# A change to a kernel

A Trainium2 kernel in Tile. Each change is traced through the code before it is run; then its result is given, and at the end why.

## The inputs

From the reference program:

~~~python
D_MODEL = 2048
BATCH = 1
SEQ = 256
DEPTH = 2
N_MIXERS = 2
HEAD_DIM = 128
ROPE_THETA = 10000.0
NORM_EPS = 1e-6
D_FF = 4 * D_MODEL
Q_BLOCK = 128
NEG = -1e30
BIG = 1e30
NSA_HEADS = D_MODEL // HEAD_DIM
NSA_KV_HEADS = 4
NSA_GROUP = NSA_HEADS // NSA_KV_HEADS
CMP_BLOCK = 32
CMP_STRIDE = 16
CMP_HIDDEN = 2 * HEAD_DIM
SLC_BLOCK = 64
SLC_TOPN = 16
SLC_QCHUNK = 64
WIN = 512
NSA_IN = NSA_HEADS * HEAD_DIM + 6 * NSA_KV_HEADS * HEAD_DIM + 3 * NSA_HEADS
DIFF_HEADS = D_MODEL // (2 * HEAD_DIM)
DIFF_IN = 3 * DIFF_HEADS * 2 * HEAD_DIM
kernel_name = "hybrid_nsa_diffattn_sqrelu_adaln"
_drawn_inputs = setup_inputs
def setup_inputs(seed: int = 0) -> dict:
    key = jax.random.key(seed)
    ks = jax.random.split(key, 24)
    f32 = jnp.float32
    D, L = D_MODEL, DEPTH
    n_nsa = (DEPTH + 1) // 2
    n_diff = DEPTH // 2
    def nrm(k, shape, s):
        return jax.random.normal(k, shape, f32) * s
    x = nrm(ks[0], (BATCH, SEQ, D), 1.0)
    c = nrm(ks[1], (BATCH, D), 1.0)
    positions = (jax.random.randint(ks[2], (BATCH, 1), 0, 1024, dtype=jnp.int32)
                 + jnp.arange(SEQ, dtype=jnp.int32)[None, :])
    return {
        "x": x,
        "c": c,
        "positions": positions,
        "ada_w": nrm(ks[3], (L, D, 6 * D), 0.5 * D ** -0.5),
        "ada_b": nrm(ks[4], (L, 6 * D), 0.01),
        "attn_norm_g": 1.0 + nrm(ks[5], (L, D), 0.02),
        "mlp_norm_g": 1.0 + nrm(ks[6], (L, D), 0.02),
        "mlp_w1": nrm(ks[7], (L, D, D_FF), D ** -0.5),
        "mlp_w2": nrm(ks[8], (L, D_FF, D), D_FF ** -0.5),
        "nsa_w_in": nrm(ks[9], (n_nsa, D, NSA_IN), D ** -0.5),
        "nsa_w_out": nrm(ks[10], (n_nsa, NSA_HEADS * HEAD_DIM, D), (NSA_HEADS * HEAD_DIM) ** -0.5),
        "nsa_q_norm": 1.0 + nrm(ks[11], (n_nsa, HEAD_DIM), 0.02),
        "nsa_k_norm": 1.0 + nrm(ks[12], (n_nsa, 3, HEAD_DIM), 0.02),
        "nsa_cmp_pos": nrm(ks[13], (n_nsa, 2, CMP_BLOCK, HEAD_DIM), 0.1),
        "nsa_cmp_w1": nrm(ks[14], (n_nsa, 2, CMP_BLOCK, HEAD_DIM, CMP_HIDDEN), (CMP_BLOCK * HEAD_DIM) ** -0.5),
        "nsa_cmp_w2": nrm(ks[15], (n_nsa, 2, CMP_HIDDEN, HEAD_DIM), CMP_HIDDEN ** -0.5),
        "diff_w_in": nrm(ks[16], (n_diff, D, DIFF_IN), D ** -0.5),
        "diff_w_out": nrm(ks[17], (n_diff, DIFF_HEADS * 2 * HEAD_DIM, D), (DIFF_HEADS * 2 * HEAD_DIM) ** -0.5),
        "diff_q_norm": 1.0 + nrm(ks[18], (n_diff, HEAD_DIM), 0.02),
        "diff_k_norm": 1.0 + nrm(ks[19], (n_diff, HEAD_DIM), 0.02),
        "diff_lambda": nrm(ks[20], (n_diff, 4, HEAD_DIM), 0.1),
        "diff_sub_norm": 1.0 + nrm(ks[21], (n_diff, 2 * HEAD_DIM), 0.02),
    }
def setup_inputs(seed=0):
    import zlib
    import numpy as np
    out = dict(_drawn_inputs(seed))
    spreads = {}
    factors = {'attn_norm_g': 8.0,
     'mlp_norm_g': 4.423,
     'nsa_q_norm': 8.0,
     'nsa_k_norm': 8.0,
     'nsa_cmp_pos': 6.113,
     'diff_q_norm': 8.0,
     'diff_k_norm': 8.0,
     'diff_sub_norm': 8.0}
    for name, (base, spread) in spreads.items():
        noise = np.random.default_rng([zlib.crc32(name.encode()), seed]).standard_normal(out[name].shape)
        drawn = base * np.exp(spread * noise) if base else spread * noise
        out[name] = __import__('jax').numpy.asarray(drawn.astype(out[name].dtype))
    for name, factor in factors.items():
        out[name] = (out[name] * factor).astype(out[name].dtype)
    return out
~~~

## The kernel

This version passes the check below.

~~~python
import math
from contextlib import ExitStack
import numpy as np
import concourse.bacc as bacc
import concourse.bass as bass
import concourse.tile as tile
from concourse import mybir
from concourse.bass_utils import run_bass_kernel_spmd
F32 = mybir.dt.float32
F32R = mybir.dt.float32r
BF16 = mybir.dt.bfloat16
I32 = mybir.dt.int32
AF = mybir.ActivationFunctionType
ALU = mybir.AluOpType
PSUM = bass.MemoryType.PSUM
P = 128
T = 256
TT = T // P
D = 2048
KT = D // P
DFF = 8192
DEPTH = 2
HP_OFF = 0
DH = 128
HALF = DH // 2
EPS = 1e-6
THETA = 10000.0
NEG = -1e30
HEADS = 16
GROUPS = 4
CMP_BLOCK = 32
CMP_STRIDE = 16
NCMP = (T - CMP_BLOCK) // CMP_STRIDE + 1
LAM_INIT = 0.8 - 0.6 * math.exp(-0.3 * 1)
GATE_PAD = 128
WS_COLS = 3 * 512 + GATE_PAD
NVEC = 6 * KT
SM_C = 0
SM_B = SM_C + KT
SM_AG = SM_B + DEPTH * NVEC
SM_MG = SM_AG + DEPTH * KT
SM_POS = SM_MG + DEPTH * KT
SM_SUB = SM_POS + 2 * CMP_BLOCK
SM_N = SM_SUB + 2
ROW_Q, ROW_KC, ROW_KS, ROW_KW, ROW_DQ, ROW_DK, ROW_LAM = 0, 1, 2, 3, 4, 5, 6
CO_ID, CO_INV, CO_RM, CO_M0 = 0, 128, 192, 193
CO_N = CO_M0 + 288
def build(nc, a):
    with tile.TileContext(nc) as tc, ExitStack() as ctx:
        emit(ctx, tc, nc, a)
def emit(ctx, tc, nc, a):
    pool = lambda name, **kw: ctx.enter_context(tc.tile_pool(name=name, **kw))
    cst = pool("cst", bufs=1)
    xp = pool("xp", bufs=1)
    actp = pool("actp", bufs=8)
    rawp = pool("rawp", bufs=5)
    adap = pool("adap", bufs=3)
    whp = pool("whp", bufs=3)
    wlp = pool("wlp", bufs=3)
    kvp = pool("kvp", bufs=1)
    sm = pool("sm", bufs=2)
    wkp = pool("wkp", bufs=1)
    mmp = pool("mmp", bufs=4, space=PSUM)
    sdp = pool("sdp", bufs=4, space=PSUM)
    V, S, G, TE = nc.vector, nc.scalar, nc.gpsimd, nc.tensor
    def act(out, in_, func=AF.Copy, **kw):
        S.activation(out=out, in_=in_, func=func, **kw)
    def tt(out, in0, in1, op):
        V.tensor_tensor(out=out, in0=in0, in1=in1, op=op)
    def stt(out, in0, scalar, in1, op0, op1, **kw):
        V.scalar_tensor_tensor(out, in0, scalar, in1, op0=op0, op1=op1, **kw)
    def ts(out, in0, s1, s2, op0, op1=None):
        if op1 is None:
            V.tensor_scalar(out, in0, s1, None, op0=op0)
        else:
            V.tensor_scalar(out, in0, s1, s2, op0=op0, op1=op1)
    def sd(name):
        return sdp.tile([P, 512], F32, tag="sd", name=name)
    smallT = cst.tile([P, SM_N], F32, name="smallT")
    nc.scalar.dma_start(smallT, a["smallT"])
    co = cst.tile([P, CO_M0], F32, name="co")
    nc.scalar.dma_start(co, a["consts"][:, :CO_M0])
    posi = cst.tile([P, 3], I32, name="posi")
    nc.scalar.dma_start(posi, a["posT"])
    xT = xp.tile([P, KT, T], F32, name="xT")
    for q in range(4):
        nc.scalar.dma_start(xT[:, q * 4:(q + 1) * 4, :], a["xT"][:, q * 4:(q + 1) * 4, :])
    ident = co[:, CO_ID:CO_ID + P]
    ones = cst.tile([P, P], F32, name="ones")
    V.memset(ones, 1.0)
    nhalf = cst.tile([P, 8], F32, name="nhalf")
    V.memset(nhalf, -0.5)
    maskb = cst.tile([P, 288], BF16, name="maskb")
    with tc.tile_pool(name="mkp", bufs=1) as mkp:
        mk = mkp.tile([P, 288], F32, name="mk")
        nc.scalar.dma_start(mk, a["consts"][:, CO_M0:CO_N])
        V.tensor_copy(maskb, mk)
    identb = cst.tile([P, P], BF16, name="identb")
    V.tensor_copy(identb, ident)
    mask0 = maskb[:, 0:272]
    maskA = maskb[:, 272:288]
    causal = maskb[:, 0:P]
    rowmask = co[:16, CO_RM:CO_RM + 1]
    cbc = cst.tile([P, D], F32, name="cbc")
    cs = cst.tile([P, KT], F32, name="cs")
    cT = smallT[:, SM_C:SM_C + KT]
    act(cs, cT, AF.Exp, scale=-1.0)
    ts(cs, cs, 1.0, None, ALU.add)
    V.reciprocal(cs, cs)
    tt(cs, cs, cT, ALU.mult)
    for q in range(4):
        ps = sd("cps")
        for j in range(4):
            dg = sm.tile([P, P], F32, tag="dg", name="dg", bufs=1)
            ts(dg, ident, cs[:, q * 4 + j:q * 4 + j + 1], None, ALU.mult)
            TE.matmul(ps[:, j * P:(j + 1) * P], ones, dg, start=True, stop=True)
        act(cbc[:, q * 512:(q + 1) * 512], ps)
    adaacc = {}
    mod = cst.tile([P, DEPTH, 6, KT], F32, name="mod")
    bT = smallT[:, SM_B:SM_B + DEPTH * NVEC].rearrange("p (l v) -> p l v", l=DEPTH)
    last_load = [None]
    def acc_tile(l, vec):
        if (l, vec) not in adaacc:
            adaacc[l, vec] = sm.tile([P, KT, 2], F32, tag="adaacc", name="adaacc", bufs=3)
        return adaacc[l, vec]
    def ada_tile(l, vec, kt):
        e = vec * KT + kt
        for j in range(2):
            r = adap.tile([P, 1024], F32, tag="ada", name="adaraw")
            if last_load[0] is not None:
                with tc.issue_after(last_load[0]):
                    nc.sync.dma_start(r, a["adaT"][l, e, :, j * 1024:(j + 1) * 1024])
            else:
                nc.sync.dma_start(r, a["adaT"][l, e, :, j * 1024:(j + 1) * 1024])
            stt(r, r, 1.0, cbc[:, j * 1024:(j + 1) * 1024], ALU.mult, ALU.mult,
                accum_out=acc_tile(l, vec)[:, kt, j:j + 1])
    def ada_one(l, vec, kt):
        e = vec * KT + kt
        ac = acc_tile(l, vec)
        stt(mod[:, l, vec, kt:kt + 1], ac[:, kt, 0:1], bT[:, l, e:e + 1], ac[:, kt, 1:2], ALU.add, ALU.add)
    def ada_vec(l, vec):
        e = vec * KT
        m = mod[:, l, vec, :]
        tt(m, acc_tile(l, vec)[:, :, 0], acc_tile(l, vec)[:, :, 1], ALU.add)
        tt(m, m, bT[:, l, e:e + KT], ALU.add)
    ada_q = []
    for l in range(DEPTH):
        for vec in range(6):
            if (l, vec) in ((0, 0), (0, 1)):
                continue
            for kt in range(KT):
                ada_q.append((l, vec, kt))
    ada_pos = [0]
    ada_credit = [0.0]
    def ada_step(rate):
        ada_credit[0] += rate
        while ada_credit[0] >= 1.0 - 1e-9 and ada_pos[0] < len(ada_q):
            l, vec, kt = ada_q[ada_pos[0]]
            ada_tile(l, vec, kt)
            ada_pos[0] += 1
            ada_credit[0] -= 1.0
            if kt == KT - 1:
                ada_vec(l, vec)
    def ada_until(l, vec):
        while ada_pos[0] < len(ada_q) and ada_q[ada_pos[0]][:2] <= (l, vec):
            ada_credit[0] = 0.0
            ada_step(1.0)
    def split(raw, n=1024):
        with tc.high_priority(offset=HP_OFF):
            return split_(raw, n)
    def split_(raw, n=1024):
        H = whp.tile([P, 1024], F32R, tag="wh", name="wH")
        L = wlp.tile([P, 1024], F32R, tag="wl", name="wL")
        act(H[:, :n], raw[:, :n])
        tt(L[:, :n], raw[:, :n], H[:, :n].bitcast(F32), ALU.subtract)
        return H, L
    def load(src, n=1024):
        raw = rawp.tile([P, 1024], F32, tag="raw", name="raw")
        with tc.high_priority(offset=HP_OFF):
            last_load[0] = nc.sync.dma_start(raw[:, :n], src).ins
        return raw
    def act_tile(name):
        return actp.tile([P, 2, 4, T], F32R, tag="act", name=name)
    def xs_mm(ps, tiles, kt, t, H, L, off, n, first, last):
        at = tiles[kt // 4]
        xh = at[:, 0, kt % 4, t * P:(t + 1) * P]
        xl = at[:, 1, kt % 4, t * P:(t + 1) * P]
        TE.matmul(ps, xh, H[:, off:off + n], start=first, stop=False)
        TE.matmul(ps, xh, L[:, off:off + n], start=False, stop=False)
        TE.matmul(ps, xl, H[:, off:off + n], start=False, stop=last)
    def ws_mm(ps, tiles, kt, H, L, off, first, last):
        at = tiles[kt // 4]
        xh = at[:, 0, kt % 4, :]
        xl = at[:, 1, kt % 4, :]
        TE.matmul(ps, H[:, off:off + P], xh, start=first, stop=False)
        TE.matmul(ps, H[:, off:off + P], xl, start=False, stop=False)
        TE.matmul(ps, L[:, off:off + P], xh, start=False, stop=last)
    def mm_tile(name):
        return mmp.tile([P, 512], F32, tag="mm", name=name)
    def xs_group(name, srcs, tiles, rate):
        ps = [mm_tile(f"{name}{t}") for t in range(TT)]
        for u in range(4):
            for hf in range(2):
                H, L = split(load(srcs(u)[:, hf * 1024:(hf + 1) * 1024]))
                for j in range(2):
                    kt = u * 4 + hf * 2 + j
                    for t in range(TT):
                        xs_mm(ps[t], tiles, kt, t, H, L, j * 512, 512, kt == 0, kt == KT - 1)
            ada_step(rate)
        return ps
    def ws_group(name, srcs, tiles, rate):
        ps = [mm_tile(f"{name}{t}") for t in range(2)]
        for u in range(4):
            for hf in range(2):
                H, L = split(load(srcs(u)[:, hf * 1024:(hf + 1) * 1024]))
                for j in range(2):
                    kt = u * 4 + hf * 2 + j
                    for n in range(4):
                        ws_mm(ps[n // 2][:, (n % 2) * T:(n % 2 + 1) * T], tiles, kt, H, L,
                              j * 512 + n * P, kt == 0 and n % 2 == 0, kt == KT - 1 and n % 2 == 1)
            ada_step(rate)
        return ps
    class Stats:
        def __init__(self):
            self.acc = None
        def add(self, kt):
            if self.acc is None:
                self.t = wkp.tile([P, 3, T], F32, tag="PT", name="nst", bufs=2)
                self.acc = self.t[:, 0, :]
                act(self.acc, xT[:, kt, :], AF.Square)
                return
            sq = sm.tile([P, T], F32, tag="nsq", name="nsq")
            act(sq, xT[:, kt, :], AF.Square)
            tt(self.acc, self.acc, sq, ALU.add)
        def rstd(self):
            ps = sd("nps")
            TE.matmul(ps[:, :T], ones, self.acc, start=True, stop=True)
            v = self.t[:, 1, :]
            ts(v, ps[:, :T], 1.0 / D, EPS, ALU.mult, ALU.add)
            y = sm.tile([P, T], F32, tag="nsq", name="ny")
            act(y, v, AF.Ln)
            act(y, y, AF.Exp, scale=-0.5)
            u = sm.tile([P, T], F32, tag="nsq", name="nu")
            stt(u, y, -0.5, v, ALU.mult, ALU.mult)
            tt(u, u, y, ALU.mult)
            r = self.t[:, 2, :]
            stt(r, u, 1.5, y, ALU.add, ALU.mult)
            return r
    def modulate(tiles, kt, rstd, A, sh):
        t = sm.tile([P, T], F32, tag="nsq", name="nt")
        stt(t, xT[:, kt, :], A, rstd, ALU.mult, ALU.mult)
        H = tiles[kt // 4][:, 0, kt % 4, :]
        act(H, t, AF.Identity, bias=sh)
        stt(tiles[kt // 4][:, 1, kt % 4, :], t, sh, H.bitcast(F32), ALU.add, ALU.subtract)
    Amod = cst.tile([P, DEPTH, 2, KT], F32, name="Amod")
    ag = smallT[:, SM_AG:SM_AG + DEPTH * KT].rearrange("p (l k) -> p l k", l=DEPTH)
    mg = smallT[:, SM_MG:SM_MG + DEPTH * KT].rearrange("p (l k) -> p l k", l=DEPTH)
    def make_A(l, which):
        stt(Amod[:, l, which, :], mod[:, l, 1 if which == 0 else 4, :], 1.0,
            (ag if which == 0 else mg)[:, l, :], ALU.add, ALU.mult)
    st = Stats()
    for kt in range(KT):
        st.add(kt)
    rstd = st.rstd()
    inv = co[:, CO_INV:CO_INV + HALF]
    trc = cst.tile([P, 3, HALF], F32, name="trc")
    trs = cst.tile([P, 3, 2, HALF], F32, name="trs")
    def trig():
        with tc.tile_pool(name="trp", bufs=1) as tp:
            pf = tp.tile([P, 3], F32, name="pf")
            V.tensor_copy(pf, posi)
            ang = tp.tile([P, 3, HALF], F32, name="ang")
            for i in range(3):
                ts(ang[:, i, :], inv, pf[:, i:i + 1], None, ALU.mult)
            magic = 1.5 * 2.0 ** 23
            kf = tp.tile([P, 3, HALF], F32, name="kf")
            ts(kf, ang, 1.0 / (2 * math.pi), magic, ALU.mult, ALU.add)
            ts(kf, kf, magic, None, ALU.subtract)
            kh = tp.tile([P, 3, HALF], F32, name="kh")
            ts(kh, kf, 2.0 ** -11, magic, ALU.mult, ALU.add)
            ts(kh, kh, magic, 2.0 ** 11, ALU.subtract, ALU.mult)
            tt(kf, kf, kh, ALU.subtract)
            p1 = 6.28125
            p2 = float(np.float32(round((2 * math.pi - p1) * 2 ** 22) / 2 ** 22))
            p3 = float(np.float32(2 * math.pi - p1 - p2))
            for p in (p1, p2, p3):
                stt(ang, kh, -p, ang, ALU.mult, ALU.add)
                stt(ang, kf, -p, ang, ALU.mult, ALU.add)
            pi = 3.1415925
            ts(ang, ang, pi, -pi, ALU.min, ALU.max)
            act(trs[:, :, 1, :], ang, AF.Sin)
            ts(trs[:, :, 0, :], trs[:, :, 1, :], -1.0, None, ALU.mult)
            stt(ang, ang, -1.0, ang, ALU.mult, ALU.max)
            ts(ang, ang, -1.0, math.pi / 2, ALU.mult, ALU.add)
            act(trc, ang, AF.Sin)
    trig()
    def rope_table(row, lo, n, name):
        rb = sm.tile([P, 2, HALF], F32, tag="rb", name="rb", bufs=1)
        nc.scalar.dma_start(rb.rearrange("p a b -> p (a b)"),
                            a["rows"][:, row * DH:(row + 1) * DH].to_broadcast([P, DH]))
        tab = cst.tile([P, 2, 2, 2, HALF], F32, tag="tab", name=name, bufs=2)
        c, s = tab[:, 0, 0:n], tab[:, 1, 0:n]
        tt(c, trc[:, lo:lo + n].unsqueeze(2).to_broadcast([P, n, 2, HALF]),
           rb.unsqueeze(1).to_broadcast([P, n, 2, HALF]), ALU.mult)
        for hh in range(2):
            tt(s[:, :, hh, :], trs[:, lo:lo + n, hh, :],
               rb[:, 1 - hh, :].unsqueeze(1).to_broadcast([P, n, HALF]), ALU.mult)
        return (tab[:, 0].rearrange("p t h e -> p t (h e)"), tab[:, 1])
    def sumsq(src, n, name):
        ss = sm.tile([P, 4], F32, tag="ss", name=name, bufs=4)
        for h in range(n):
            jk = sm.tile([P, DH], F32, tag="jk", name="jk", bufs=1)
            act(jk[:src.shape[0], :], src[:, h, :], AF.Square, accum_out=ss[:src.shape[0], h:h + 1])
        return ss
    def rope(dst, src, tab, t, n, np_=P):
        C, Sn = tab
        t2 = sm.tile([P, 4, DH], F32, tag="t2", name="t2", bufs=1)
        tt(dst, src, C[:np_, t].unsqueeze(1).to_broadcast([np_, n, DH]), ALU.mult)
        for hh in range(2):
            tt(t2[:np_, :n, hh * HALF:(hh + 1) * HALF], src[:, :, (1 - hh) * HALF:(2 - hh) * HALF],
               Sn[:np_, t, hh].unsqueeze(1).to_broadcast([np_, n, HALF]), ALU.mult)
        tt(dst, dst, t2[:np_, :n], ALU.add)
    def k_norm_rope(src, tab, t, n, np_=P):
        ss = sumsq(src, n, "kss")
        r = sm.tile([P, 4], F32, tag="ss", name="krs", bufs=4)
        ts(r[:np_, :n], ss[:np_, :n], 1.0 / DH, EPS, ALU.mult, ALU.add)
        G.tensor_tensor(out=r[:np_, :n], in0=r[:np_, :n], in1=nhalf[:np_, :n], op=ALU.pow)
        kn = sm.tile([P, 4, DH], F32, tag="qr", name="kn")
        for h in range(n):
            act(kn[:np_, h, :], src[:, h, :], AF.Copy, scale=r[:np_, h:h + 1])
        kr = sm.tile([P, 4, DH], F32, tag="qr", name="kr")
        rope(kr[:np_, :n], kn[:np_, :n], tab, t, n, np_)
        return kr
    def q_norm_rope(src, tab, t):
        ss = sumsq(src, 4, "qss")
        qs = sm.tile([P, 2, 4], F32, tag="qs", name="qs", bufs=4)
        ts(qs[:, 0], ss, EPS * DH, None, ALU.add)
        G.tensor_tensor(out=qs[:, 0], in0=qs[:, 0], in1=nhalf[:, :4], op=ALU.pow)
        ts(qs[:, 1], qs[:, 0], -1.0, None, ALU.mult)
        qr = sm.tile([P, 4, DH], F32, tag="qr", name="qr")
        rope(qr, src, tab, t, 4)
        return qr, qs
    def transpose4(src):
        ps = sd("tps")
        for h in range(4):
            TE.transpose(ps[:, h * P:(h + 1) * P], src[:, h, :], ident)
        return ps.rearrange("p (h t) -> p h t", h=4)
    def w_out_phase(name, src, tiles, l, rate):
        stn = Stats()
        for nb in range(4):
            ps = ws_group(f"{name}{nb}_", lambda u: src[nb, u], tiles, rate)
            if nb == 0:
                ada_until(l, 2)
            for n in range(4):
                kt = nb * 4 + n
                stt(xT[:, kt, :], ps[n // 2][:, (n % 2) * T:(n % 2 + 1) * T], mod[:, l, 2, kt:kt + 1],
                    xT[:, kt, :], ALU.mult, ALU.add)
                stn.add(kt)
        return stn
    def mlp(l, stn, rates, final):
        ada_until(l, 4)
        make_A(l, 1)
        r = stn.rstd()
        h2 = [act_tile(f"h2_{l}_{i}") for i in range(4)]
        for kt in range(KT):
            modulate(h2, kt, r, Amod[:, l, 1, kt:kt + 1], mod[:, l, 3, kt:kt + 1])
        stx = Stats()
        for c in range(4):
            hid = [act_tile(f"hd_{l}_{c}_{i}") for i in range(4)]
            for nb in range(4):
                ps = ws_group(f"m1_{l}_{c}_{nb}_", lambda u: a["w1"][l, c * 4 + nb, u], h2, rates[c == 0])
                for b in range(2):
                    rl = sm.tile([P, 512], F32, tag="qr", name="rl")
                    act(rl, ps[b], AF.Relu)
                    sq = sm.tile([P, 512], F32, tag="pp", name="sq", bufs=4)
                    act(sq, rl, AF.Square)
                    kt = nb * 4 + b * 2
                    H = hid[nb][:, 0, b * 2:b * 2 + 2, :]
                    act(H, sq.rearrange("p (a t) -> p a t", a=2))
                    tt(hid[nb][:, 1, b * 2:b * 2 + 2, :], sq.rearrange("p (a t) -> p a t", a=2),
                       H.bitcast(F32), ALU.subtract)
            if c == 0:
                ada_until(l, 5)
            for nb in range(4):
                ps = ws_group(f"m2_{l}_{c}_{nb}_", lambda u: a["w2"][l, c, nb, u], hid, rates[0])
                for n in range(4):
                    kt = nb * 4 + n
                    stt(xT[:, kt, :], ps[n // 2][:, (n % 2) * T:(n % 2 + 1) * T],
                        mod[:, l, 5, kt:kt + 1], xT[:, kt, :], ALU.mult, ALU.add)
                    if c == 3 and not final:
                        stx.add(kt)
                if c == 3 and final:
                    nc.scalar.dma_start(a["out"][:, nb * 4:(nb + 1) * 4, :], xT[:, nb * 4:(nb + 1) * 4, :])
        return stx
    h = [act_tile(f"h_{i}") for i in range(4)]
    kT = kvp.tile([P, GROUPS, 528], F32, tag="kT", name="kT")
    Vt = kvp.tile([P, TT, 2, 512], F32, tag="Vt", name="Vt")
    vcmp = cst.tile([16, GROUPS, DH], F32, name="vcmp")
    gate = cst.tile([P, TT, 48], F32, name="gate")
    kcT = [actp.tile([P, GROUPS, 272], F32, tag="act", name=f"kcT{i}") for i in range(2)]
    for i in range(2):
        V.memset(kcT[i][:, :, 256:272], 0.0)
    ps_c = [[mm_tile(f"psc{i}{b}") for b in range(2)] for i in range(2)]
    ps_v = [sd(f"psv{t}") for t in range(TT)]
    ps_g = sd("psg")
    for kt in range(KT):
        ada_tile(0, 1, kt)
        ada_tile(0, 0, kt)
        ada_one(0, 1, kt)
        ada_one(0, 0, kt)
        stt(Amod[:, 0, 0, kt:kt + 1], mod[:, 0, 1, kt:kt + 1], 1.0, ag[:, 0, kt:kt + 1], ALU.add, ALU.mult)
        H, L = split(load(a["ws"][kt, :, :1024]))
        H2, L2 = split(load(a["ws"][kt, :, 1024:], WS_COLS - 1024), WS_COLS - 1024)
        modulate(h, kt, rstd, Amod[:, 0, 0, kt:kt + 1], mod[:, 0, 0, kt:kt + 1])
        f, la = kt == 0, kt == KT - 1
        for i in range(2):
            for n in range(4):
                ws_mm(ps_c[i][n // 2][:, (n % 2) * T:(n % 2 + 1) * T], h, kt, H, L, i * 512 + n * P, f and n % 2 == 0,
                      la and n % 2 == 1)
        for t in range(TT):
            xs_mm(ps_v[t], h, kt, t, H2, L2, 0, 512, f, la)
        ws_mm(ps_g[:, :T], h, kt, H2, L2, 512, f, la)
    for i in range(2):
        for b in range(2):
            act(kcT[i][:, b * 2:b * 2 + 2, 0:T], ps_c[i][b].rearrange("p (g t) -> p g t", g=2))
    for t in range(TT):
        act(Vt[:, t, 0, :], ps_v[t])
    gT = wkp.tile([P, T], F32, tag="PcT", name="gT", bufs=2)
    act(gT[:48, :], ps_g[:48, :T])
    for t in range(TT):
        ps = sd("gps")
        TE.transpose(ps[:, :48], gT[:48, t * P:(t + 1) * P], ident[:48, :48])
        act(gate[:, t, :], ps[:, :48], AF.Exp, scale=-1.0)
    ts(gate, gate, 1.0, None, ALU.add)
    V.reciprocal(gate, gate)
    tab_c = rope_table(ROW_KC, 2, 1, "tab_c")
    posE = smallT[:, SM_POS:SM_POS + 2 * CMP_BLOCK]
    w2c = wkp.tile([P, 2, 2, DH], F32, tag="qT", name="w2c", bufs=1)
    nc.scalar.dma_start(w2c, a["cw2"])
    for i in range(2):
        hp = sd("hidps")
        kv = kcT[i].rearrange("p g (n l) -> p l g n", l=CMP_STRIDE)
        for lu in range(4):
            raws = [load(a["cw1"][i, lu, :, q * 1024:(q + 1) * 1024]) for q in range(2)]
            bl = actp.tile([P, 8, 4, 16], F32, tag="act", name="bl")
            l0 = lu * 8
            n0 = l0 // CMP_STRIDE
            tt(bl, kv[:, l0 % CMP_STRIDE:l0 % CMP_STRIDE + 8, :, n0:n0 + 16],
               posE[:, i * CMP_BLOCK + l0:i * CMP_BLOCK + l0 + 8].unsqueeze(2).unsqueeze(3)
               .to_broadcast([P, 8, 4, 16]), ALU.add)
            for j in range(8):
                TE.matmul(hp[:64, :256], bl[:, j].rearrange("p g n -> p (g n)"),
                          raws[j // 4][:, j % 4 * 256:(j % 4 + 1) * 256], start=(l0 + j == 0), stop=(l0 + j == 31))
            ada_step(0.7)
        e = wkp.tile([64, 256], F32, tag="PcT", name="he", bufs=2)
        act(e, hp[:64, :256], AF.Exp, scale=-1.0)
        ts(e, e, 1.0, None, ALU.add)
        V.reciprocal(e, e)
        tt(e, hp[:64, :256], e, ALU.mult)
        tp = sd("htp")
        for f in range(2):
            TE.transpose(tp[:, f * 64:(f + 1) * 64], e[:, f * P:(f + 1) * P], ident[:64, :64])
        if i == 0:
            hT = wkp.tile([P, 2, 64], F32, tag="PcT", name="hT", bufs=2)
            V.tensor_copy(hT, tp[:, :128].rearrange("p (f n) -> p f n", f=2))
            kp = sd("kcp")
            for f in range(2):
                TE.matmul(kp[:64, :DH], hT[:, f, :], w2c[:, 0, f, :], start=(f == 0), stop=(f == 1))
            kr = k_norm_rope(kp[:64, :DH].unsqueeze(1), tab_c, 0, 1, 64)
            kq = sd("kcq")
            TE.transpose(kq[:, :64], kr[:64, 0, :], ident[:64, :64])
            V.tensor_copy(kT[:, :, 256:272], kq[:, :64].rearrange("p (g n) -> p g n", g=4))
        else:
            hT = wkp.tile([P, 2, 64], F32, tag="PcT", name="hTv", bufs=2)
            V.tensor_copy(hT, tp[:, :128].rearrange("p (f n) -> p f n", f=2))
            vp = sd("vcp")
            for g in range(4):
                for f in range(2):
                    TE.matmul(vp[:16, g * DH:(g + 1) * DH], hT[:, f, g * 16:(g + 1) * 16], w2c[:, 1, f, :],
                              start=(f == 0), stop=(f == 1))
            ts(vcmp.rearrange("p g d -> p (g d)"), vp[:16, :], rowmask, None, ALU.mult)
    tab_ks = rope_table(ROW_KS, 0, 2, "tab_ks")
    tab_kw = rope_table(ROW_KW, 0, 2, "tab_kw")
    NR = 0.8
    blocks = a["wi"]
    for bi, tab, offs in ((0, tab_ks, (128, 0)), (1, tab_kw, (272, 400))):
        ps = xs_group(f"k{bi}_", lambda u: blocks[bi, u], h, NR)
        for t in range(TT):
            kr = k_norm_rope(ps[t].rearrange("p (g d) -> p g d", g=4), tab, t, 4)
            tp = transpose4(kr)
            act(kT[:, :, offs[t]:offs[t] + P], tp)
    ps = xs_group("vw_", lambda u: blocks[2, u], h, NR)
    for t in range(TT):
        act(Vt[:, t, 1, :], ps[t])
    tab_q = rope_table(ROW_Q, 0, 2, "tab_q")
    o = []
    for g in range(GROUPS):
        ps = xs_group(f"q{g}_", lambda u: blocks[3 + g, u], h, NR)
        qT = wkp.tile([P, 4, TT, P], F32, tag="qT", name="qT", bufs=1)
        qss = []
        for t in range(TT):
            qr, qs = q_norm_rope(ps[t].rearrange("p (g d) -> p g d", g=4), tab_q, t)
            qss.append(qs)
            tp = transpose4(qr)
            act(qT[:, :, t, :], tp)
        og = act_tile(f"o_{g}")
        o.append(og)
        for r in range(4):
            hd = g * 4 + r
            kg = kT[:, g]
            Pt = []
            for t in range(TT):
                s1 = sd("sc1")
                Pm = sm.tile([P, 528], F32, tag="pp", name="Pm", bufs=4)
                mx = sm.tile([P, 3], F32, tag="mx", name="mx", bufs=4)
                su = sm.tile([P, 3], F32, tag="mx", name="su", bufs=4)
                if t == 0:
                    TE.matmul(s1[:, :272], qT[:, r, t, :], kg[:, 128:400], start=True, stop=False)
                    TE.matmul(s1[:, :272], identb, mask0, start=False, stop=True)
                    segs = ((2, s1[:, 144:272], Pm[:, 0:128]), (1, s1[:, 0:128], Pm[:, 128:256]),
                            (0, s1[:, 128:144], Pm[:, 512:528]))
                else:
                    s2 = sd("sc2")
                    TE.matmul(s1[:, :272], qT[:, r, t, :], kg[:, 0:272], start=True, stop=False)
                    TE.matmul(s1[:, 0:128], identb, causal, start=False, stop=False)
                    TE.matmul(s1[:, 256:272], identb, maskA, start=False, stop=True)
                    TE.matmul(s2[:, :256], qT[:, r, t, :], kg[:, 272:528], start=True, stop=False)
                    TE.matmul(s2[:, 128:256], identb, causal, start=False, stop=True)
                    segs = ((2, s2[:, 0:256], Pm[:, 256:512]), (1, s1[:, 0:256], Pm[:, 0:256]),
                            (0, s1[:, 256:272], Pm[:, 512:528]))
                for b, src, _ in segs:
                    V.tensor_reduce(out=mx[:, b:b + 1], in_=src, axis=mybir.AxisListType.X, op=ALU.max)
                ts(mx, mx, qss[t][:, 1, r:r + 1], None, ALU.mult)
                for b, src, dst in segs:
                    act(dst, src, AF.Exp, scale=qss[t][:, 0, r:r + 1], bias=mx[:, b:b + 1],
                        accum_out=su[:, b:b + 1])
                V.reciprocal(su, su)
                tt(su, su, gate[:, t, hd:hd + 33:16], ALU.mult)
                for b, _, dst in segs:
                    ts(dst, dst, su[:, b:b + 1], None, ALU.mult)
                Pt.append(Pm)
            PT = wkp.tile([P, 2, 384], F32, tag="PT", name="PT", bufs=2)
            PcT = wkp.tile([16, TT, P], F32, tag="PcT", name="PcT", bufs=2)
            for br in range(2):
                pp = sd("ptps")
                if br == 0:
                    srcs = (Pt[0][:, 128:256], Pt[1][:, 128:256], Pt[1][:, 0:128])
                else:
                    srcs = (Pt[0][:, 0:128], Pt[1][:, 256:384], Pt[1][:, 384:512])
                for j, s_ in enumerate(srcs):
                    TE.transpose(pp[:, j * P:(j + 1) * P], s_, ident)
                TE.transpose(pp[:16, 384:512], Pt[br][:, 512:528], ident)
                if br == 0:
                    act(PT[:, br, :], pp[:, :384])
                else:
                    V.tensor_copy(PT[:, br, :], pp[:, :384])
                V.tensor_copy(PcT[:, br, :], pp[:16, 384:512])
            ops = sd("ops")
            for br in range(2):
                TE.matmul(ops[:, 0:T], Vt[:, 0, br, g * DH:(g + 1) * DH], PT[:, br, 0:T],
                          start=(br == 0), stop=False)
                TE.matmul(ops[:, P:T], Vt[:, 1, br, g * DH:(g + 1) * DH], PT[:, br, T:384],
                          start=False, stop=False)
            TE.matmul(ops[:, 0:T], vcmp[:, g, :], PcT.rearrange("p a b -> p (a b)"), start=False, stop=True)
            act(og[:, 0, r, :], ops[:, 0:T])
            tt(og[:, 1, r, :], ops[:, 0:T], og[:, 0, r, :].bitcast(F32), ALU.subtract)
    stn = w_out_phase("nwo", a["nwo"], o, 0, NR)
    stx = mlp(0, stn, (0.3, 1.0), False)
    ada_until(1, 1)
    make_A(1, 0)
    r = stx.rstd()
    h1 = [act_tile(f"h1_{i}") for i in range(4)]
    for kt in range(KT):
        modulate(h1, kt, r, Amod[:, 1, 0, kt:kt + 1], mod[:, 1, 0, kt:kt + 1])
    tab_dq = rope_table(ROW_DQ, 0, 2, "tab_dq")
    tab_dk = rope_table(ROW_DK, 0, 2, "tab_dk")
    lamb = sm.tile([P, 4, DH], F32, tag="t2", name="lamb", bufs=1)
    nc.scalar.dma_start(lamb.rearrange("p a b -> p (a b)"),
                        a["rows"][:, ROW_LAM * DH:(ROW_LAM + 4) * DH].to_broadcast([P, 4 * DH]))
    lamt = cst.tile([P, 4], F32, name="lamt")
    lj = sm.tile([P, DH], F32, tag="jk", name="lj", bufs=1)
    for i in range(2):
        stt(lj, lamb[:, 2 * i, :], 1.0, lamb[:, 2 * i + 1, :], ALU.mult, ALU.mult,
            accum_out=lamt[:, i:i + 1])
    act(lamt[:, 0:2], lamt[:, 0:2], AF.Exp)
    tt(lamt[:, 2:3], lamt[:, 0:1], lamt[:, 1:2], ALU.subtract)
    ts(lamt[:, 3:4], lamt[:, 2:3], LAM_INIT, -1.0, ALU.add, ALU.mult)
    nlam = lamt[:, 3:4]
    subg = cst.tile([P, 2], F32, name="subg")
    ts(subg, smallT[:, SM_SUB:SM_SUB + 2], 1.0 - LAM_INIT, None, ALU.mult)
    DR = 0.75
    od = []
    for g in range(4):
        ps = xs_group(f"dv{g}_", lambda u: a["di"][g * 3, u], h1, DR)
        vd = kvp.tile([P, TT, 512], F32, tag="Vt", name="vd", bufs=1)
        for t in range(TT):
            act(vd[:, t, :], ps[t])
        kd = kvp.tile([P, 4, TT, P], F32, tag="kT", name="kd", bufs=1)
        ps = xs_group(f"dk{g}_", lambda u: a["di"][g * 3 + 1, u], h1, DR)
        for t in range(TT):
            kr = k_norm_rope(ps[t].rearrange("p (g d) -> p g d", g=4), tab_dk, t, 4)
            act(kd[:, :, t, :], transpose4(kr))
        ps = xs_group(f"dq{g}_", lambda u: a["di"][g * 3 + 2, u], h1, DR)
        qT = wkp.tile([P, 4, TT, P], F32, tag="qT", name="dqT", bufs=1)
        qss = []
        for t in range(TT):
            qr, qs = q_norm_rope(ps[t].rearrange("p (g d) -> p g d", g=4), tab_dq, t)
            qss.append(qs)
            act(qT[:, :, t, :], transpose4(qr))
        og = act_tile(f"od_{g}")
        od.append(og)
        for hh in range(2):
            aT = wkp.tile([P, 2, 384], F32, tag="PT", name="aT", bufs=2)
            aps = sd("aps")
            for t in range(TT):
                n = (t + 1) * P
                s = sd("dsc").rearrange("p (c k) -> p c k", c=2)
                for c in range(2):
                    TE.matmul(s[:, c, :n], qT[:, hh * 2 + c, t, :],
                              kd[:, hh * 2 + c].rearrange("p t k -> p (t k)")[:, :n],
                              start=True, stop=False)
                    TE.matmul(s[:, c, t * P:n], identb, causal, start=False, stop=True)
                mx = sm.tile([P, 3], F32, tag="mx", name="dmx", bufs=4)
                su = sm.tile([P, 3], F32, tag="mx", name="dsu", bufs=4)
                V.tensor_reduce(out=mx[:, 0:2], in_=s[:, :, :n], axis=mybir.AxisListType.X, op=ALU.max)
                tt(mx[:, 0:2], mx[:, 0:2], qss[t][:, 1, hh * 2:hh * 2 + 2], ALU.mult)
                Pm = sm.tile([P, 2, T], F32, tag="pp", name="dPm", bufs=4)
                for c in range(2):
                    act(Pm[:, c, :n], s[:, c, :n], AF.Exp, scale=qss[t][:, 0, hh * 2 + c:hh * 2 + c + 1],
                        bias=mx[:, c:c + 1], accum_out=su[:, c:c + 1])
                V.reciprocal(su[:, 0:2], su[:, 0:2])
                tt(su[:, 1:2], su[:, 1:2], nlam, ALU.mult)
                ts(Pm[:, 1, :n], Pm[:, 1, :n], su[:, 1:2], None, ALU.mult)
                stt(Pm[:, 0, :n], Pm[:, 0, :n], su[:, 0:1], Pm[:, 1, :n], ALU.mult, ALU.add)
                for j in range(t + 1):
                    TE.transpose(aps[:, (t + j) * P:(t + j + 1) * P], Pm[:, 0, j * P:(j + 1) * P], ident)
            V.tensor_copy(aT[:, 0, :], aps[:, :384])
            ops = sd("dops").rearrange("p (t e) -> p t e", t=2)
            TE.matmul(ops[:, 0, :], aT[:, 0, 0:P], vd[:, 0, hh * T:(hh + 1) * T], start=True, stop=True)
            for j in range(2):
                TE.matmul(ops[:, 1, :], aT[:, 0, (1 + j) * P:(2 + j) * P], vd[:, j, hh * T:(hh + 1) * T],
                          start=(j == 0), stop=(j == 1))
            ss = sm.tile([P, 4], F32, tag="ss", name="dss", bufs=4)
            on = sm.tile([P, TT, T], F32, tag="pp", name="on", bufs=4)
            for t in range(TT):
                act(on[:, t, :], ops[:, t, :], AF.Square, accum_out=ss[:, t:t + 1])
            ts(ss[:, 0:2], ss[:, 0:2], 1.0 / T, EPS, ALU.mult, ALU.add)
            G.tensor_tensor(out=ss[:, 2:4], in0=ss[:, 0:2], in1=nhalf[:, 0:2], op=ALU.pow)
            for t in range(TT):
                act(on[:, t, :], ops[:, t, :], AF.Copy, scale=ss[:, 2 + t:3 + t])
            tp = sd("otp").rearrange("p (e t) -> p e t", e=2)
            for e in range(2):
                for t in range(TT):
                    TE.transpose(tp[:, e, t * P:(t + 1) * P], on[:, t, e * P:(e + 1) * P], ident)
            for e in range(2):
                Hd = og[:, 0, hh * 2 + e, :]
                act(Hd, tp[:, e, :], AF.Copy, scale=subg[:, e:e + 1])
                stt(og[:, 1, hh * 2 + e, :], tp[:, e, :], subg[:, e:e + 1], Hd.bitcast(F32),
                    ALU.mult, ALU.subtract)
    stn = w_out_phase("dwo", a["dwo"], od, 1, DR)
    mlp(1, stn, (0.3, 1.0), True)
    ada_until(DEPTH - 1, 5)
def c_(v):
    return np.ascontiguousarray(v)
def kernel(x, c, positions, ada_w, ada_b, attn_norm_g, mlp_norm_g, mlp_w1, mlp_w2,
           nsa_w_in, nsa_w_out, nsa_q_norm, nsa_k_norm, nsa_cmp_pos, nsa_cmp_w1, nsa_cmp_w2,
           diff_w_in, diff_w_out, diff_q_norm, diff_k_norm, diff_lambda, diff_sub_norm):
    f = lambda v: np.asarray(v)
    (x, c, positions, ada_w, ada_b, attn_norm_g, mlp_norm_g, mlp_w1, mlp_w2, nsa_w_in, nsa_w_out,
     nsa_q_norm, nsa_k_norm, nsa_cmp_pos, nsa_cmp_w1, nsa_cmp_w2, diff_w_in, diff_w_out, diff_q_norm,
     diff_k_norm, diff_lambda, diff_sub_norm) = [f(v) for v in (
         x, c, positions, ada_w, ada_b, attn_norm_g, mlp_norm_g, mlp_w1, mlp_w2, nsa_w_in, nsa_w_out,
         nsa_q_norm, nsa_k_norm, nsa_cmp_pos, nsa_cmp_w1, nsa_cmp_w2, diff_w_in, diff_w_out, diff_q_norm,
         diff_k_norm, diff_lambda, diff_sub_norm)]
    def fm(v):
        return v.reshape(-1, P).T
    def units(w):
        k, n = w.shape
        return c_(w.reshape(k // 512, 4, P, n // 512, 512).transpose(3, 0, 2, 1, 4).reshape(
            n // 512, k // 512, P, 2048))
    ins = {}
    ins["xT"] = c_(x[0].T.reshape(KT, P, T).transpose(1, 0, 2))
    ins["smallT"] = c_(np.concatenate(
        [fm(c[0]), fm(ada_b.reshape(-1)), fm(attn_norm_g.reshape(-1)), fm(mlp_norm_g.reshape(-1)),
         nsa_cmp_pos[0].reshape(2 * CMP_BLOCK, DH).T, fm(diff_sub_norm[0])], axis=1))
    ins["rows"] = c_(np.concatenate(
        [nsa_q_norm[0], nsa_k_norm[0].reshape(-1), diff_q_norm[0], diff_k_norm[0],
         diff_lambda[0].reshape(-1)])[None, :])
    cpos = positions[0][np.minimum(CMP_STRIDE * (np.arange(P) % 16) + CMP_BLOCK - 1, T - 1)]
    ins["posT"] = c_(np.stack([positions[0, :P], positions[0, P:], cpos], axis=1))
    ins["adaT"] = c_(ada_w.transpose(0, 2, 1).reshape(DEPTH, NVEC, P, D))
    wi = nsa_w_in[0]
    q_, kc, vc, ks, vs, kw, vw, ga = np.split(wi, [2048, 2560, 3072, 3584, 4096, 4608, 5120], axis=1)
    ins["ws"] = c_(np.concatenate(
        [kc, vc, vs, ga, np.zeros((D, GATE_PAD - 48), np.float32)], axis=1).reshape(KT, P, WS_COLS))
    ins["wi"] = units(np.concatenate([ks, kw, vw, q_], axis=1))
    ins["nwo"] = units(nsa_w_out[0])
    dq, dk, dv = np.split(diff_w_in[0], 3, axis=1)
    ins["di"] = units(np.concatenate(
        [m[:, i * 512:(i + 1) * 512] for i in range(4) for m in (dv, dk, dq)], axis=1))
    ins["dwo"] = units(diff_w_out[0])
    ins["w1"] = c_(np.stack([units(mlp_w1[l]) for l in range(DEPTH)]))
    ins["w2"] = c_(np.stack([np.stack([units(mlp_w2[l, i * 2048:(i + 1) * 2048]) for i in range(4)])
                             for l in range(DEPTH)]))
    ins["cw1"] = c_(nsa_cmp_w1[0].reshape(2, 4, 8, DH, 256).transpose(0, 1, 3, 2, 4).reshape(2, 4, DH, 2048))
    ins["cw2"] = c_(nsa_cmp_w2[0].reshape(2, 2, P, DH).transpose(2, 0, 1, 3))
    qi = np.arange(P)
    caus = np.where(qi[None, :] <= qi[:, None], 0.0, NEG)
    def cmask(t):
        n = np.arange(16)
        tok = qi[:, None] + t * P
        m = np.where((CMP_STRIDE * n + CMP_BLOCK - 1)[None, :] <= tok, 0.0, NEG)
        m[:, NCMP] = np.where(tok[:, 0] < CMP_BLOCK - 1, 0.0, NEG)
        return m
    inv = (THETA ** (-np.arange(HALF) / HALF)).astype(np.float32)
    ins["consts"] = c_(np.concatenate(
        [np.eye(P), np.broadcast_to(inv, (P, HALF)), (np.arange(P) < NCMP)[:, None],
         caus, cmask(0), caus, cmask(1)], axis=1).astype(np.float32))
    nc = bacc.Bacc("TRN2", target_bir_lowering=False, num_devices=1)
    a = {n: nc.dram_tensor(n, list(v.shape), mybir.dt.from_np(v.dtype), kind="ExternalInput").ap()
         for n, v in ins.items()}
    a["out"] = nc.dram_tensor("out_xT", [P, KT, T], F32, kind="ExternalOutput").ap()
    build(nc, a)
    nc.finalize() if not nc.is_finalized() else None
    res = run_bass_kernel_spmd(nc, [ins], core_ids=[0])
    o = res.results[0]["out_xT"]
    return c_(np.asarray(o).transpose(1, 0, 2).reshape(D, T).T)[None]
~~~

## The check

Each version is built for the chip and then run in the instruction-level simulator with its race detector on. The run must end, and the outputs must be finite and agree with the reference within bounds. A version can fail by a data race, a semaphore race, a deadlock, NaN or inf, wrong values, a read of memory that it has not written, or a refusal by the build. The simulator fills memory that was never written with NaN and refuses most reads of bytes that still belong to an earlier tile. Tile gives a tile its slot at its first write; tiles of one tag take their slots in the order in which the code first writes them, while other ready work may be reordered; a deadlock over slots is found when the kernel is built.

## Change 1, to the kernel above

~~~diff
--- before.py
+++ after.py
@@ -21,6 +21,8 @@
 DFF = 8192
 DEPTH = 2
 HP_OFF = 0
+PS_MM, PS_SD, PS_SC = 3, 5, 0
+NEARLY = 2
 DH = 128
 HALF = DH // 2
 EPS = 1e-6
@@ -60,8 +62,9 @@
     kvp = pool("kvp", bufs=1)
     sm = pool("sm", bufs=2)
     wkp = pool("wkp", bufs=1)
-    mmp = pool("mmp", bufs=4, space=PSUM)
-    sdp = pool("sdp", bufs=4, space=PSUM)
+    mmp = pool("mmp", bufs=PS_MM, space=PSUM)
+    sdp = pool("sdp", bufs=PS_SD, space=PSUM)
+    scp = pool("scp", bufs=PS_SC, space=PSUM) if PS_SC else sdp
     V, S, G, TE = nc.vector, nc.scalar, nc.gpsimd, nc.tensor
     def act(out, in_, func=AF.Copy, **kw):
         S.activation(out=out, in_=in_, func=func, **kw)
@@ -76,6 +79,8 @@
             V.tensor_scalar(out, in0, s1, s2, op0=op0, op1=op1)
     def sd(name):
         return sdp.tile([P, 512], F32, tag="sd", name=name)
+    def sc(name):
+        return scp.tile([P, 512], F32, tag="sc" if PS_SC else "sd", name=name)
     smallT = cst.tile([P, SM_N], F32, name="smallT")
     nc.scalar.dma_start(smallT, a["smallT"])
     co = cst.tile([P, CO_M0], F32, name="co")
@@ -208,9 +213,8 @@
                         xs_mm(ps[t], tiles, kt, t, H, L, j * 512, 512, kt == 0, kt == KT - 1)
             ada_step(rate)
         return ps
-    def ws_group(name, srcs, tiles, rate):
-        ps = [mm_tile(f"{name}{t}") for t in range(2)]
-        for u in range(4):
+    def ws_part(ps, srcs, tiles, rate, us):
+        for u in us:
             for hf in range(2):
                 H, L = split(load(srcs(u)[:, hf * 1024:(hf + 1) * 1024]))
                 for j in range(2):
@@ -219,6 +223,9 @@
                         ws_mm(ps[n // 2][:, (n % 2) * T:(n % 2 + 1) * T], tiles, kt, H, L,
                               j * 512 + n * P, kt == 0 and n % 2 == 0, kt == KT - 1 and n % 2 == 1)
             ada_step(rate)
+    def ws_group(name, srcs, tiles, rate):
+        ps = [mm_tile(f"{name}{t}") for t in range(2)]
+        ws_part(ps, srcs, tiles, rate, range(4))
         return ps
     class Stats:
         def __init__(self):
@@ -347,10 +354,16 @@
         return ps.rearrange("p (h t) -> p h t", h=4)
     def w_out_phase(name, src, tiles, l, rate):
         stn = Stats()
+        early = [[mm_tile(f"{name}{nb}_{t}") for t in range(2)] for nb in range(NEARLY)]
+        for nb in range(NEARLY):
+            ws_part(early[nb], lambda u: src[nb, u], tiles, rate, range(3))
+        ada_until(l, 2)
         for nb in range(4):
-            ps = ws_group(f"{name}{nb}_", lambda u: src[nb, u], tiles, rate)
-            if nb == 0:
-                ada_until(l, 2)
+            if nb < NEARLY:
+                ps = early[nb]
+                ws_part(ps, lambda u: src[nb, u], tiles, rate, range(3, 4))
+            else:
+                ps = ws_group(f"{name}{nb}_", lambda u: src[nb, u], tiles, rate)
             for n in range(4):
                 kt = nb * 4 + n
                 stt(xT[:, kt, :], ps[n // 2][:, (n % 2) * T:(n % 2 + 1) * T], mod[:, l, 2, kt:kt + 1],
@@ -401,7 +414,7 @@
     for i in range(2):
         V.memset(kcT[i][:, :, 256:272], 0.0)
     ps_c = [[mm_tile(f"psc{i}{b}") for b in range(2)] for i in range(2)]
-    ps_v = [sd(f"psv{t}") for t in range(TT)]
+    ps_v = [sc(f"psv{t}") for t in range(TT)]
     ps_g = sd("psg")
     for kt in range(KT):
         ada_tile(0, 1, kt)
@@ -510,7 +523,7 @@
             kg = kT[:, g]
             Pt = []
             for t in range(TT):
-                s1 = sd("sc1")
+                s1 = sc("sc1")
                 Pm = sm.tile([P, 528], F32, tag="pp", name="Pm", bufs=4)
                 mx = sm.tile([P, 3], F32, tag="mx", name="mx", bufs=4)
                 su = sm.tile([P, 3], F32, tag="mx", name="su", bufs=4)
@@ -520,7 +533,7 @@
                     segs = ((2, s1[:, 144:272], Pm[:, 0:128]), (1, s1[:, 0:128], Pm[:, 128:256]),
                             (0, s1[:, 128:144], Pm[:, 512:528]))
                 else:
-                    s2 = sd("sc2")
+                    s2 = sc("sc2")
                     TE.matmul(s1[:, :272], qT[:, r, t, :], kg[:, 0:272], start=True, stop=False)
                     TE.matmul(s1[:, 0:128], identb, causal, start=False, stop=False)
                     TE.matmul(s1[:, 256:272], identb, maskA, start=False, stop=True)
@@ -614,7 +627,7 @@
             aps = sd("aps")
             for t in range(TT):
                 n = (t + 1) * P
-                s = sd("dsc").rearrange("p (c k) -> p c k", c=2)
+                s = sc("dsc").rearrange("p (c k) -> p c k", c=2)
                 for c in range(2):
                     TE.matmul(s[:, c, :n], qT[:, hh * 2 + c, t, :],
                               kd[:, hh * 2 + c].rearrange("p t k -> p (t k)")[:, :n],
~~~

### Trace

1. The diff, hunk by hunk.
 - Constants: `PS_MM, PS_SD, PS_SC = 3, 5, 0` and `NEARLY = 2`.
 - Pools: `mmp` goes from 4 to 3 PSUM slots (tag "mm"), `sdp` from 4 to 5 (tag "sd"); `scp` becomes `sdp` because `PS_SC` is 0.
 - New `sc(name)`: a [P, 512] F32 tile from `scp`, with tag "sd" here.
 - `ws_group` is split: `ws_part(ps, srcs, tiles, rate, us)` holds the loop over u, and `ws_group` allocates two mm tiles and calls it with `range(4)`.
 - `w_out_phase`: allocates `early`, 2 x 2 mm tiles, runs u = 0..2 for nb 0 and 1, then `ada_until(l, 2)`, then u = 3 for each, then nb 2 and 3 as before.
 - Opening projection: `ps_v` from `sc`; `ps_c` and `ps_g` are untouched.
 - NSA scores: `s1`, `s2` from `sc`.
 - Differential scores: `s` from `sc`.

2. PSUM total. Each tile is 512 fp32 = 2 KiB, one bank. 3 + 5 + 0 = 8 banks, and the Trainium skill's PSUM page gives 8 banks per partition. The pools fit, and the conditional creates no zero-slot pool. Space closes.

3. The helper `sc`. With `PS_SC` = 0 the expression `"sc" if PS_SC else "sd"` gives "sd", and `scp` is `sdp`. So every renamed tile takes the same tag and shape as earlier, with one more slot. In the NSA loop, `s1` and `s2` are followed by `ptps` and `ops`; each is written and evacuated in turn, and five slots are more than the four that served. At the differential loop `aps` is allocated before `s`, but its first write is the transpose after the first `s` is used; `aps`, two `s`, `ops` and `otp` are near each other. These places close on the slot count.

4. `ws_part` and `ws_group`. Called with `range(4)`, u runs 0, 1, 2, 3 and kt = u*4 + hf*2 + j runs 0..15. `start` is `kt == 0 and n % 2 == 0`, `stop` is `kt == KT - 1 and n % 2 == 1`, as earlier. `ada_step(rate)` still sits inside the u loop. For ordinary groups the split changes nothing; only the "mm" slot count does. One group holds two of three slots, so an ordinary group fits.

5. The flags in `w_out_phase`. For nb 0, u = 0..2 covers kt 0..11 with start at kt 0, then u = 3 covers kt 12..15 with stop at 15. Nb 1's matmuls lie between, but its tiles are separate, each a bank of its own. Could nb 1's start clear nb 0's bits? The skill's PSUM page confines the clear to the bank that holds the output. The arithmetic stays right, if the tiles can all be live. The `lambda u: src[nb, u]` is called inside the same iteration, so nb is the intended value.

6. How many "mm" tiles must be live in the opening projection? `ps_c = [[mm_tile(f"psc{i}{b}") for b in range(2)] for i in range(2)]` makes four: psc00, psc01, psc10, psc11. All take tag "mm" through `mm_tile`, which passes no bufs of its own, so three slots serve four tiles.
 First trip, kt = 0: i = 0, n = 0, 1 write psc00 (slot 0); n = 2, 3 write psc01 (slot 1); i = 1, n = 0, 1 write psc10 (slot 2); n = 2, 3 first-write psc11, which needs a fourth slot.
 A slot is released after the last accessor of its tile. The readers of psc00 are `act(kcT[i][:, b * 2:b * 2 + 2, 0:T], ps_c[i][b]...)`, which come after the kt loop and depend on the kt = 15 matmuls.

7. Can the scheduler get around it by running the other tiles ahead? Suppose psc11's matmuls are set aside and the work of psc00, psc01 and psc10 proceeds through kt. Each psc11 matmul reads the H and L of its kt: `ws_mm(..., H, L, i * 512 + n * P, ...)`. So H and L of kt cannot be released while psc11 has no slot.
 `whp` has bufs=3 with tag "wh"; `wlp` has the same for "wl". Kt 0 takes wh for H(0) and H2(0); H2(0) is freed after the `ps_v` and `ps_g` matmuls. Kt 1: H(1) takes the third slot and H2(1) takes the one H2(0) left; it frees too. Kt 2: H(2) takes that one. Now the three slots hold H(0), H(1), H(2), each awaiting psc11's matmuls. H2(2) needs a slot and none frees.
 psc00 cannot reach kt 15, since later H tiles are first written after H2(2) on the same tag. So psc00, psc01 and psc10 never complete, no "mm" slot is released, psc11 never starts, and H(0) stays held. The cycle is closed: psc11 waits for a slot from psc00, psc00 waits for weights of kt 3 and beyond, the weights wait for psc11.
 Reordering therefore buys about two trips and no more. No higher schedule freedom remains, because tiles of one tag take slots in code order.

8. Could an "mm" slot be free otherwise? `ps_v` and `ps_g` come from "sd": three of five slots. They hold nothing of tag "mm" and give it none. No other mm tile exists before this point, so all three slots are held by psc00, psc01 and psc10 alone.

9. The remaining place, `early` in `w_out_phase`. The four early tiles are first-written in order: nb 0's two in kt 0, then nb 1's two. Early[1][1] is the fourth with three slots. Early[0] frees after `stt(xT[:, kt, :], ...)`, which follows nb 0's u = 3 matmuls, whose H is first written after that of nb 1's u = 0..2. With "wh" at three slots, nb 1's first H tiles are held by early[1][1]'s unstarted matmuls; three such tiles fill the pool and nb 0's u = 3 weights find none. The same cycle appears a second time, later in the program.

10. Weighing. The renamed score tiles, the split loop, the accumulate flags and the bank total close. Two places need four live "mm" tiles from a pool of three; the first, in the opening projection, is met before the other and on every schedule. No data is computed wrongly in that state, because the fourth tile is never granted a bank rather than sharing one. The forecast is a deadlock over slots, found at the build, first at psc11 in the kt loop.

Verdict before the run: it deadlocks (chance of passing: 2 in 100).

### Result

The version deadlocked.

~~~text
DeadlockException: Deadlock detected!
Tile psc11_283 (needed by I-338, InstMatmult from kernel.py::200) is waiting for a slot of tag 'mm' of pool 'mmp' (bufs=3); all of that tag's slots are held by psc00_280, psc01_281, psc10_282.
Tile wH_440 (needed by I-442, InstActivation from kernel.py::70) is waiting for a slot of tag 'wh' of pool 'whp' (bufs=3); all of that tag's slots are held by wH_306, wH_370, wH_434.
Tile rb_2160 (needed by I-2161, InstDMACopy from kernel.py::306) is waiting for a slot of tag 'rb' (without tag= or offset=, a tile's tag is its name) of pool 'sm' (bufs=1); all of that tag's slots are held by rb_1538.
Tile tab_kw_1540 (needed by I-1541, InstTensorTensor from kernel.py::72) is waiting for a slot of tag 'tab' of pool 'cst' (bufs=2); all of that tag's slots are held by tab_c_1331, tab_ks_1534.
Tile raw_624 (needed by I-625, InstDMACopy from kernel.py::185) is waiting for a slot of tag 'raw' (without tag= or offset=, a tile's tag is its name) of pool 'rawp' (bufs=5); all of that tag's slots are held by raw_438, raw_496, raw_502, raw_560, raw_566.
If the tiles on a line above must be live at the same time, raise bufs= for their tag or give some of them another tag.
  line 736, in kernel: build(nc, a)
  line 51, in build: with tile.TileContext(nc) as tc, ExitStack() as ctx:
~~~

## Trying a fix

Steps 6 and 7 already found this fault: psc11_283 waits for tag 'mm' of `mmp` (bufs=3), held by psc00_280, psc01_281 and psc10_282, while wH_440 waits behind three held wH tiles. `PS_MM` must be 4, which also supplies the four `early` tiles of step 9; `PS_SD` must then return to 4.

~~~diff
--- before.py
+++ after.py
@@ -22,5 +22,5 @@
 DEPTH = 2
 HP_OFF = 0
-PS_MM, PS_SD, PS_SC = 3, 5, 0
+PS_MM, PS_SD, PS_SC = 4, 4, 0
 NEARLY = 2
 DH = 128
~~~

Four mm slots hold all of `ps_c`, and later both `early` pairs. The total stays 4 + 4 + 0 = 8 banks. The sd tiles, score tiles included, have the four slots that served the passing kernel. Nb 2 gets its slots once nb 0 is consumed after `ada_until(l, 2)`, and that work needs no mm tile. The remaining risk is the new order of weights and ada loads, which shows no cycle. Chance of passing: 94 in 100.

The patched version passed the check.

The pass confirms that four "mm" slots end the deadlock; the patched version was not run on a chip. It cures the fault and gives up the fifth "sd" slot. "`PS_MM` must be 4" and "`PS_SD` must then return to 4" are too strict: the counts ask for at least 4, and eight banks allow "sd" at most 4. The same line serves `early`; no run tested those hunks alone.

## Why change 1 failed

The rule that decides the case is that a tile whose tag has no free slot waits until one of that tag is released, and work that depends on the waiting tile cannot supply the release. The message shows the wait. In the passing kernel `mmp` had bufs=4, which gave each of the four accumulators of `ps_c` its own slot for the whole kt loop.

On a chip. The build stops while the instructions are being ordered, so no program exists and nothing reaches a chip.

The trace in hindsight. The forecast of a deadlock was right. Steps 6 and 7 decided it: the count of live accumulators, and the weights as the link that reordering could not get around. Step 9's second cycle, `early` with four tiles on three slots, recounts correctly, but the build stopped with the first cycle in its message, so the second was not shown by itself. The patched version has neither, because its `PS_MM` is 4 and all four early tiles get slots.

To carry over. When PSUM slots are moved between pools, count for each tag the tiles that must stay live together, here four accumulators over the whole kt loop, and compare that with bufs, even where the loop itself is unchanged.
